# Start-of-attention order of GpSimd query residuals and bias masks, and splitting of the ScalarE query staging in the prompt phase

A Trainium2 kernel in raw Bass, reviewed for correctness before it was run.

## The reference

~~~python
import math
import jax, jax.numpy as jnp
from jax import lax
import numpy as np
D_MODEL = 1024
BATCH = 1
SEQ = 1024
DEPTH = 1
DEC_BATCH = 1
DEC_SEQ = 512
PAST_LEN = 128
HEAD_DIM = 64
NA_HEADS = 8
WG_HEADS = 8
WG_KV_HEADS = 2
WG_GROUP = WG_HEADS // WG_KV_HEADS
NA_WIDTH = NA_HEADS * HEAD_DIM
WG_WIDTH = WG_HEADS * HEAD_DIM
WG_KV_WIDTH = WG_KV_HEADS * HEAD_DIM
MIX_WIDTH = NA_WIDTH + WG_WIDTH
IN_WIDTH = 3 * NA_WIDTH + WG_WIDTH + 2 * WG_KV_WIDTH
D_FF = -(-8 * D_MODEL // (3 * 256)) * 256
GRID_W = 64
NA_WIN_ROWS = 8
NA_WIN_COLS = 16
N_META = 16
WINDOW = 128
BLOCK = 128
T5_BUCKETS = 32
T5_MAX_DIST = 128
EPS = 1e-6
NEG_INF = -1e30
SPLITS = (NA_WIDTH, 2 * NA_WIDTH, 3 * NA_WIDTH, 3 * NA_WIDTH + WG_WIDTH,
          3 * NA_WIDTH + WG_WIDTH + WG_KV_WIDTH)
kernel_name = "hybrid_na_swa_encoder"
def _rmsnorm(x, g):
    xf = x.astype(jnp.float32)
    y = xf * lax.rsqrt(jnp.mean(xf * xf, axis=-1, keepdims=True) + EPS)
    return (y * g.astype(jnp.float32)).astype(x.dtype)
def _t5_bucket(rel):
    half = T5_BUCKETS // 2
    max_exact = half // 2
    ret = jnp.where(rel > 0, half, 0)
    n = jnp.abs(rel)
    nf = jnp.maximum(n, 1).astype(jnp.float32)
    large = max_exact + (jnp.log(nf / max_exact) / math.log(T5_MAX_DIST / max_exact)
                         * (half - max_exact)).astype(jnp.int32)
    large = jnp.minimum(large, half - 1)
    return ret + jnp.where(n < max_exact, n, large)
def _softmax_with_sink(logits, sink):
    s = jnp.broadcast_to(sink, logits.shape[:-1] + (1,))
    p = jax.nn.softmax(jnp.concatenate([logits, s], axis=-1), axis=-1)
    return p[..., :-1]
def _neighbourhood_attn(q, k, v, rpb):
    B, L = q.shape[0], q.shape[1]
    N = L - N_META
    rows = N // GRID_W
    wr = min(NA_WIN_ROWS, rows)
    wc = NA_WIN_COLS
    scale = HEAD_DIM ** -0.5
    qm, km, vm = q[:, :N_META], k[:, :N_META], v[:, :N_META]
    qg = q[:, N_META:].reshape(B, rows, GRID_W, NA_HEADS, HEAD_DIM)
    kg = k[:, N_META:].reshape(B, rows, GRID_W, NA_HEADS, HEAD_DIM)
    vg = v[:, N_META:].reshape(B, rows, GRID_W, NA_HEADS, HEAD_DIM)
    row_start = jnp.clip(jnp.arange(rows) - wr // 2, 0, rows - wr)
    cols = jnp.arange(GRID_W)
    col_start = jnp.clip(cols - wc // 2, 0, GRID_W - wc)
    col_idx = col_start[:, None] + jnp.arange(wc)[None, :]
    dcol = col_idx - cols[:, None]
    rpb32 = rpb.astype(jnp.float32)
    def row_fn(r):
        rs = row_start[r]
        q_r = lax.dynamic_index_in_dim(qg, r, axis=1, keepdims=False)
        k_rows = lax.dynamic_slice_in_dim(kg, rs, wr, axis=1)
        v_rows = lax.dynamic_slice_in_dim(vg, rs, wr, axis=1)
        k_win = k_rows[:, :, col_idx]
        v_win = v_rows[:, :, col_idx]
        drow = rs + jnp.arange(wr) - r
        bias = rpb32[:, drow[None, :, None] + NA_WIN_ROWS - 1,
                     dcol[:, None, :] + NA_WIN_COLS - 1]
        s_win = jnp.einsum('bqhd,bwqchd->bhqwc', q_r, k_win).astype(jnp.float32) * scale + bias[None]
        s_meta = jnp.einsum('bqhd,bmhd->bhqm', q_r, km).astype(jnp.float32) * scale
        logits = jnp.concatenate([s_meta, s_win.reshape(B, NA_HEADS, GRID_W, wr * wc)], axis=-1)
        p = jax.nn.softmax(logits, axis=-1).astype(v.dtype)
        p_meta = p[..., :N_META]
        p_win = p[..., N_META:].reshape(B, NA_HEADS, GRID_W, wr, wc)
        return (jnp.einsum('bhqm,bmhd->bqhd', p_meta, vm)
                + jnp.einsum('bhqwc,bwqchd->bqhd', p_win, v_win))
    out = lax.map(row_fn, jnp.arange(rows))
    out = out.transpose(1, 0, 2, 3, 4).reshape(B, N, NA_WIDTH)
    s_m = jnp.einsum('bmhd,bnhd->bhmn', qm, km).astype(jnp.float32) * scale
    p_m = jax.nn.softmax(s_m, axis=-1).astype(v.dtype)
    out_m = jnp.einsum('bhmn,bnhd->bmhd', p_m, vm).reshape(B, N_META, NA_WIDTH)
    return jnp.concatenate([out_m, out], axis=1)
def _windowed_gqa(q, k, v, t5_table, sink):
    B, L = q.shape[0], q.shape[1]
    N = L - N_META
    nblk = N // BLOCK
    scale = HEAD_DIM ** -0.5
    t5 = t5_table.astype(jnp.float32)
    sink_b = sink.astype(jnp.float32).reshape(WG_KV_HEADS, WG_GROUP, 1, 1)
    qm, km, vm = q[:, :N_META], k[:, :N_META], v[:, :N_META]
    qr, kr, vr = q[:, N_META:], k[:, N_META:], v[:, N_META:]
    qb = qr.reshape(B, nblk, BLOCK, WG_KV_HEADS, WG_GROUP, HEAD_DIM)
    pad = ((0, 0), (BLOCK, BLOCK), (0, 0), (0, 0))
    kp = jnp.pad(kr, pad)
    vp = jnp.pad(vr, pad)
    band_idx = jnp.arange(nblk)[:, None] * BLOCK + jnp.arange(3 * BLOCK)[None, :]
    kb = kp[:, band_idx]
    vb = vp[:, band_idx]
    i = jnp.arange(BLOCK)
    j = jnp.arange(3 * BLOCK)
    rel_band = (j[None, :] - BLOCK) - i[:, None]
    s_idx = jnp.arange(nblk)[:, None, None] * BLOCK - BLOCK + j[None, None, :]
    mask = (s_idx >= 0) & (s_idx < N) & (jnp.abs(rel_band)[None] <= WINDOW)
    bias_band = t5[_t5_bucket(rel_band)].transpose(2, 0, 1).reshape(
        WG_KV_HEADS, WG_GROUP, BLOCK, 3 * BLOCK)
    s_band = jnp.einsum('bnihgd,bnjhd->bnhgij', qb, kb).astype(jnp.float32) * scale + bias_band
    s_band = jnp.where(mask[None, :, None, None], s_band, NEG_INF)
    t_pos = jnp.arange(nblk)[:, None] * BLOCK + i[None, :]
    rel_meta = jnp.arange(N_META)[None, None, :] - (N_META + t_pos[:, :, None])
    bias_meta = t5[_t5_bucket(rel_meta)].transpose(0, 3, 1, 2).reshape(
        nblk, WG_KV_HEADS, WG_GROUP, BLOCK, N_META)
    s_meta = jnp.einsum('bnihgd,bmhd->bnhgim', qb, km).astype(jnp.float32) * scale + bias_meta[None]
    p = _softmax_with_sink(jnp.concatenate([s_meta, s_band], axis=-1), sink_b).astype(v.dtype)
    out = (jnp.einsum('bnhgim,bmhd->bnihgd', p[..., :N_META], vm)
           + jnp.einsum('bnhgij,bnjhd->bnihgd', p[..., N_META:], vb))
    out = out.reshape(B, N, WG_WIDTH)
    qmg = qm.reshape(B, N_META, WG_KV_HEADS, WG_GROUP, HEAD_DIM)
    k_mq = jnp.concatenate([km, kr[:, :BLOCK]], axis=1)
    v_mq = jnp.concatenate([vm, vr[:, :BLOCK]], axis=1)
    qpos = jnp.arange(N_META)
    kpos = jnp.arange(N_META + BLOCK)
    rel_m = kpos[None, :] - qpos[:, None]
    mask_m = (kpos[None, :] < N_META) | (jnp.abs(rel_m) <= WINDOW)
    bias_m = t5[_t5_bucket(rel_m)].transpose(2, 0, 1).reshape(
        WG_KV_HEADS, WG_GROUP, N_META, N_META + BLOCK)
    s_m = jnp.einsum('bmhgd,bjhd->bhgmj', qmg, k_mq).astype(jnp.float32) * scale + bias_m
    s_m = jnp.where(mask_m, s_m, NEG_INF)
    p_m = _softmax_with_sink(s_m, sink_b).astype(v.dtype)
    out_m = jnp.einsum('bhgmj,bjhd->bmhgd', p_m, v_mq).reshape(B, N_META, WG_WIDTH)
    return jnp.concatenate([out_m, out], axis=1)
def _layer(x, t5_table, norm1_g, w_in, qn_a_g, kn_a_g, rpb_a, qn_b_g, kn_b_g, sink_b,
           outn_a_g, outn_b_g, w_out, norm2_g, w_gate, w_up, w_down):
    B, L = x.shape[0], x.shape[1]
    h = _rmsnorm(x, norm1_g)
    proj = h @ w_in
    qa, ka, va, qb, kb, vb = jnp.split(proj, SPLITS, axis=-1)
    qa = _rmsnorm(qa.reshape(B, L, NA_HEADS, HEAD_DIM), qn_a_g)
    ka = _rmsnorm(ka.reshape(B, L, NA_HEADS, HEAD_DIM), kn_a_g)
    va = va.reshape(B, L, NA_HEADS, HEAD_DIM)
    qb = _rmsnorm(qb.reshape(B, L, WG_HEADS, HEAD_DIM), qn_b_g)
    kb = _rmsnorm(kb.reshape(B, L, WG_KV_HEADS, HEAD_DIM), kn_b_g)
    vb = vb.reshape(B, L, WG_KV_HEADS, HEAD_DIM)
    oa = _neighbourhood_attn(qa, ka, va, rpb_a)
    ob = _windowed_gqa(qb, kb, vb, t5_table, sink_b)
    mix = jnp.concatenate([_rmsnorm(oa, outn_a_g), _rmsnorm(ob, outn_b_g)], axis=-1)
    x = x + mix @ w_out
    h = _rmsnorm(x, norm2_g)
    x = x + (jax.nn.silu(h @ w_gate) * (h @ w_up)) @ w_down
    return x
def _encode(x, meta_tokens, t5_table, norm1_g, w_in, qn_a_g, kn_a_g, rpb_a, qn_b_g, kn_b_g,
            sink_b, outn_a_g, outn_b_g, w_out, norm2_g, w_gate, w_up, w_down):
    B = x.shape[0]
    meta = jnp.broadcast_to(meta_tokens[None].astype(x.dtype), (B, N_META, x.shape[-1]))
    h = jnp.concatenate([meta, x], axis=1)
    for l in range(DEPTH):
        h = _layer(h, t5_table, norm1_g[l], w_in[l], qn_a_g[l], kn_a_g[l], rpb_a[l],
                   qn_b_g[l], kn_b_g[l], sink_b[l], outn_a_g[l], outn_b_g[l], w_out[l],
                   norm2_g[l], w_gate[l], w_up[l], w_down[l])
    return h[:, N_META:]
def setup_inputs(seed: int = 0) -> dict:
    key = jax.random.key(seed)
    ks = jax.random.split(key, 20)
    f32 = jnp.float32
    def nrm(k, shape, scale):
        return jax.random.normal(k, shape, f32) * scale
    def gain(k, shape):
        return 1.0 + 0.02 * jax.random.normal(k, shape, f32)
    return {
        "x_prompt": nrm(ks[0], (BATCH, SEQ, D_MODEL), 1.0),
        "x_sample": nrm(ks[1], (DEC_BATCH, DEC_SEQ, D_MODEL), 1.0),
        "meta_tokens": nrm(ks[2], (N_META, D_MODEL), 1.0),
        "t5_table": nrm(ks[3], (T5_BUCKETS, WG_HEADS), 0.1),
        "norm1_g": gain(ks[4], (DEPTH, D_MODEL)),
        "w_in": nrm(ks[5], (DEPTH, D_MODEL, IN_WIDTH), D_MODEL ** -0.5),
        "qn_a_g": gain(ks[6], (DEPTH, HEAD_DIM)),
        "kn_a_g": gain(ks[7], (DEPTH, HEAD_DIM)),
        "rpb_a": nrm(ks[8], (DEPTH, NA_HEADS, 2 * NA_WIN_ROWS - 1, 2 * NA_WIN_COLS - 1), 0.1),
        "qn_b_g": gain(ks[9], (DEPTH, HEAD_DIM)),
        "kn_b_g": gain(ks[10], (DEPTH, HEAD_DIM)),
        "sink_b": nrm(ks[11], (DEPTH, WG_HEADS), 0.5),
        "outn_a_g": gain(ks[12], (DEPTH, NA_WIDTH)),
        "outn_b_g": gain(ks[13], (DEPTH, WG_WIDTH)),
        "w_out": nrm(ks[14], (DEPTH, MIX_WIDTH, D_MODEL), MIX_WIDTH ** -0.5),
        "norm2_g": gain(ks[15], (DEPTH, D_MODEL)),
        "w_gate": nrm(ks[16], (DEPTH, D_MODEL, D_FF), D_MODEL ** -0.5),
        "w_up": nrm(ks[17], (DEPTH, D_MODEL, D_FF), D_MODEL ** -0.5),
        "w_down": nrm(ks[18], (DEPTH, D_FF, D_MODEL), D_FF ** -0.5),
    }
def reference(x_prompt, x_sample, meta_tokens, t5_table, norm1_g, w_in, qn_a_g, kn_a_g, rpb_a,
              qn_b_g, kn_b_g, sink_b, outn_a_g, outn_b_g, w_out, norm2_g, w_gate, w_up, w_down):
    y_prompt = _encode(x_prompt, meta_tokens, t5_table, norm1_g, w_in, qn_a_g, kn_a_g, rpb_a,
                       qn_b_g, kn_b_g, sink_b, outn_a_g, outn_b_g, w_out, norm2_g,
                       w_gate, w_up, w_down)
    y_sample = _encode(x_sample, meta_tokens, t5_table, norm1_g, w_in, qn_a_g, kn_a_g, rpb_a,
                       qn_b_g, kn_b_g, sink_b, outn_a_g, outn_b_g, w_out, norm2_g,
                       w_gate, w_up, w_down)
    return (y_prompt, y_sample)
_drawn_inputs = setup_inputs
def setup_inputs(seed=0):
    import zlib
    import numpy as np
    out = dict(_drawn_inputs(seed))
    spreads = {}
    factors = {'qn_a_g': 4.822,
     'kn_a_g': 5.285,
     'qn_b_g': 4.968,
     'kn_b_g': 4.933,
     'sink_b': 8.0,
     'outn_a_g': 15.765,
     'outn_b_g': 15.586,
     'norm2_g': 5.117,
     't5_table': 3.443,
     'rpb_a': 3.094}
    for name, (base, spread) in spreads.items():
        noise = np.random.default_rng([zlib.crc32(name.encode()), seed]).standard_normal(out[name].shape)
        drawn = base * np.exp(spread * noise) if base else spread * noise
        out[name] = __import__('jax').numpy.asarray(drawn.astype(out[name].dtype))
    for name, factor in factors.items():
        out[name] = (out[name] * factor).astype(out[name].dtype)
    return out
~~~

## The kernel before

This version passed the check below.

Parts that the change does not touch are left out, as marked.

~~~python
from contextlib import ExitStack
import numpy as np
import concourse.bass as bass
from concourse import mybir
F32 = mybir.dt.float32
F32R = mybir.dt.float32r
ALU = mybir.AluOpType
ACT = mybir.ActivationFunctionType
P = 128
D = 1024
KT = D // P
SEG = 512
NSEG = 3
NA = 8
HD = 64
META = 16
FF = 2816
NF = FF // P
GRID = 64
SCALE = HD ** -0.5
EPS = 1e-6
WIN = 384
MK = META + 2
KEYS = MK + WIN
SLOTS = NA + 4
SEG_TILES = SEG // P
GEO = {"prompt": (16, 8), "sample": (8, 16)}
NT = {"prompt": 8, "sample": 4}
SEGS = {"prompt": (0, 1), "sample": (2,)}
PAD_A = 32
LEN_A = 800
LEN_BM = 144
LEN_B = 656
REL_M = 271
REL_B = 767
LEN_T5 = REL_M + REL_B
MASKED = -1e30
PHASES = [("prompt", "A"), ("prompt", "B"), ("sample", "A"), ("sample", "B")]
GROUP = 4
RING = 3
# ... lines 41 to 46 left out
def hybrid_encoder_layer(nc, x_prompt, x_sample, meta_tokens, t5_table, norm1_g, w_in, qn_a_g, kn_a_g,
# ... lines 48 to 52 left out
    BASE, END = 16512, 229344
# ... lines 54 to 182 left out
    line_a_dram = nc.dram_tensor("line_a_dram", [6, NA, LEN_A], F32, kind="Internal").ap()
    line_b_dram = nc.dram_tensor("line_b_dram", [3, NA, LEN_B], F32, kind="Internal").ap()
    table_a = nc.dram_tensor("table_a", [2, 3, NA, P, WIN], F32, kind="Internal").ap()
    table_b = nc.dram_tensor("table_b", [3, NA, P, KEYS], F32, kind="Internal").ap()
    y_dram = nc.dram_tensor("y_dram", [8, P, D], F32, kind="Internal").ap()
    rt_dram = nc.dram_tensor("rt_dram", [16, 16, P], F32, kind="Internal").ap()
    with ExitStack() as ctx:
        bank = [ctx.enter_context(nc.psum_tensor(f"bank{i}", [P, 512], F32)) for i in range(8)]
        def sem(name):
            return ctx.enter_context(nc.semaphore(name))
# ... lines 193 to 317 left out
        def product(pe, out, lhs, rhs, start, stop):
            pe.matmul(out, lhs[0], rhs[0], start=start, stop=False, skip_group_check=True)
            pe.matmul(out, lhs[0], rhs[1], start=False, stop=False, skip_group_check=True)
            return pe.matmul(out, lhs[1], rhs[0], start=False, stop=stop, skip_group_check=True)
        def f32(ap):
            return ap.bitcast(F32)
        END_OF = {}
# ... lines 325 to 327 left out
        def norm_tiles(g):
            first = 0 if g == 0 else 5 + 4 * (g - 1)
            src = x_of["sample"] if g == 2 else x_of["prompt"]
            t0 = 0 if g == 2 else g * SEG
            tiles = [(first + i, P, i * P, src[t0 + i * P:t0 + (i + 1) * P, :]) for i in range(4)]
# ... lines 333 to 363 left out
        def v_dests(g, kind, i):
            c = 8 if kind == "kvb" else i * 2
            out = []
            if kind == "kvb":
                t0 = 0 if g == 2 else 4 * g
                parts = [(bank[6], 0, P, t0)]
            elif g == 2:
                parts = [(bank[6], 0, P, 0)]
            else:
                parts = [(bank[6 + j], 64 * g, 64, 4 * j) for j in range(2)]
            for b, p0, rows, t0 in parts:
                src = b[0:rows, :].rearrange("p (t f) -> p t f", f=P)
                dst = vhl[p0:p0 + rows, t0:t0 + 4, bass.ds(c, 2), :]
# ... lines 377 to 379 left out
        def k_parts(g, kind, i):
# ... lines 381 to 385 left out
            for u0, w, k, c0 in spans:
                for e in range(2):
                    own = slice(64 * e, 64 * e + 64)
                    src = rt[own, u0:u0 + w].rearrange("p (o c) -> p o c", o=1)
                    for half in ((e,) if kind == "kv" else (e, 1 - e)):
# ... lines 391 to 396 left out
        HEADS = [(a, p, hh) for a in range(4) for p in range(4) for hh in range(2)]
        TILES = {"prompt": (0, 128), "sample": (128, 192)}
        HEADS_OF = {"prompt": (0, 16), "sample": (16, 32)}
# ... lines 400 to 404 left out
        class Head:
            def __init__(self, h):
# ... lines 407 to 410 left out
                self.rows, self.cols = GEO[self.seq]
                self.first, self.end = first_tile(h), first_tile(h + 1)
                deep = self.seq == "sample"
                self.ahead = 2 if deep else 1
                self.qs = qs[self.seq][h % (4 if deep else 2)]
                self.q_free = first_tile(max(h - (3 if deep else 1), 16 if deep else 0))
# ... lines 417 to 421 left out
                self.o_banks = 4 + 2 * self.hh if not deep else 4 + 2 * self.hh + h // 2 % 2
                self.own = slice(64 * self.hh, 64 * self.hh + 64)
                self.other = slice(64 - 64 * self.hh, P - 64 * self.hh)
                self.chunk = self.p if self.group == "A" else self.p + 4
                self.v_col = (self.p * 2 + self.hh) * HD if self.group == "A" else (self.p // 2) * HD + 512
            def q_parts(self):
                out = []
                for j, g in enumerate(SEGS[self.seq]):
# ... lines 430 to 450 left out
            def bias_kind(self, k, n):
                if self.seq == "sample" and self.h % 3 == 2:
                    return spare[:, k, SEG:SEG + n]
                b = bias[self.hh if self.seq == "prompt" else self.h % 3]
                return b[:, k * KEYS:k * KEYS + n]
            def bias_rows(self, k):
                if self.seq == "sample" and self.h % 2:
                    return spare[:, 3 + k, SEG:SEG + WIN]
                return bias_rows[:, k, :]
# ... lines 460 to 473 left out
            def rinv_q(self):
                c = self.h // 2 % 2 * self.nt * P if self.seq == "sample" else 0
                return rinv_q[:, c:c + self.nt * P]
            def scale_parts(self):
# ... lines 478 to 498 left out
        def pair_beside(m, seq):
            for pair in range(HEADS_OF[seq][0] // 2, HEADS_OF[seq][1] // 2):
                if first_tile(2 * pair + 2) + 2 == m:
                    return pair
            return None
        def mix_tile(i, slot):
            flat = qm[:, :, :, :].rearrange("p g k c -> p g (k c)")
# ... lines 506 to 509 left out
        PASS = NF // 2
        LAST = NSEG * PASS
        def cycles(eng, body):
            for g in range(NSEG):
                body(PASS * g, g, 0)
                body(PASS * g + 1, g, 1)
                with eng.Fori(PASS * g + 2, PASS * g + PASS - 1) as c:
                    body(c, g, None)
                body(PASS * g + PASS - 1, g, PASS - 1)
        X, Y, Z, W = (bank[i][:, 0:2 * P] for i in (0, 1, 2, 3))
        SLOT_BANK = (X, Y, Z, X, W, Z, W)
        SLOT_FRESH = (0, 1, 2, 4, 5)
        A21_OR_S2, S1 = (bank[i][:, :].rearrange("p (k c) -> p k c", c=P) for i in (7, 6))
        S_NEEDED = {1: 4, 2: 3, 4: 2, 5: 4}
        ST_POOL = (0, 3, 4, 5, 6)
        T_NEEDED = {1: 4, 2: 4, 4: 6, 6: 8}
# ... lines 526 to 537 left out
        ORDER = ((1, 1), (0, 1), (1, 0))
        DOWN_BANK = (bank[4], bank[5])
# ... lines 540 to 545 left out
        def _(sp):
# ... lines 547 to 563 left out
            def lay_out_a0(c):
                R, W = GEO["prompt"]
# ... lines 566 to 589 left out
            with nc.allow_non_contiguous_dma("bias rows of 31 and per-head gains"):
# ... lines 591 to 610 left out
                for q, seq in enumerate(("prompt", "sample")):
                    R, W = GEO[seq]
                    nt = NT[seq]
                    for k in range(3):
                        t = (0, 1, nt - 1)[k]
                        shift = (base_of_tile(t, nt) - t) * W
                        if seq == "sample":
                            c0, n = -15, 31
                        else:
# ... lines 620 to 637 left out
            def bias_load(h):
                H = Head(h)
# ... lines 640 to 654 left out
            def double_q(h):
                H = Head(h)
                sp.wait_ge(q_hi, h + 1)
                sp.dma_start(f32(H.qs[0][H.other, :]), f32(H.qs[0][H.own, :])).then_inc(q_dup[H.hh], 16)
            def store_sums(pair):
# ... lines 660 to 662 left out
            def spread_sums(pair):
                H = Head(2 * pair)
# ... lines 665 to 670 left out
            def lay_out_a1(c):
                R, W = GEO["sample"]
# ... lines 673 to 676 left out
            def attention_first(seq):
                first = HEADS_OF[seq][0]
                sp.wait_ge(w_lo, 36 if seq == "prompt" else 54)
                sp.dma_start(mask_a[:, :, :], c_mask_a[first // 16]).then_inc(att_const, 16)
                bias_load(first)
            def attention_loads(seq):
                first, end = HEADS_OF[seq]
                ahead = Head(first).ahead
                if ahead == 2:
                    bias_load(first + 1)
                    double_q(first + 2)
                for h in range(first, end):
                    if h + ahead < end:
                        bias_load(h + ahead)
                    if first < h < end - ahead:
                        double_q(h + ahead)
                    if h < 16:
                        lay_out_a1(h)
# ... lines 695 to 700 left out
                    if h in (25, 27):
                        sp.wait_ge(bias_ready, 24)
                        wo_load(0 if h == 25 else 1)
                if seq == "prompt":
                    sp.wait_ge(scored, first_tile(end - 1))
                    norm_first(2, (0, 1), 2)
                store_sums(end // 2 - 1)
                if seq == "prompt":
                    sp.wait_ge(scored, first_tile(end))
                    norm_first(2, (2,), 2)
                spread_sums(end // 2 - 1)
            sp.wait_ge(w_lo, 18)
            first_weights(1)
            norm_rest(1)
            phase_end(sp, END_OF["norm1"])
            weight_loads(1)
            attention_first("prompt")
            phase_end(sp, END_OF["proj1"])
            attention_loads("prompt")
            sp.wait_ge(o_done, TILES["prompt"][1] // GROUP)
            first_weights(2)
            norm_rest(2)
            phase_end(sp, END_OF["norm2"])
            weight_loads(2)
            attention_first("sample")
            phase_end(sp, END_OF["proj2"])
            attention_loads("sample")
            gate_cols = w_gate[0].rearrange("(k p) c -> p k c", p=P)
            up_cols = w_up[0].rearrange("(k p) c -> p k c", p=P)
# ... lines 730 to 734 left out
            def out_tile(t):
                return y_of["prompt"][t * P:(t + 1) * P, :] if t < 8 else y_of["sample"][(t - 8) * P:(t - 7) * P, :]
            def store_y(g):
                for t in range(4):
# ... lines 739 to 744 left out
            def ffn_cycle(c, g, q):
# ... lines 746 to 759 left out
                if q == 0 and g == 0:
# ... lines 761 to 763 left out
                    ffn_down(0)
            sp.wait_ge(o_done, TILES["sample"][1] // GROUP)
            for k in range(4, KT):
                if k == 6:
                    sp.wait_ge(o_scaled, 16)
                wo_load(k)
            sp.dma_start(g2[:, :], norm2_g.broadcast_to((P, D))).then_inc(g2_in, 16)
            x_tiles = [x_of[q].rearrange("(t p) d -> p t d", p=P) for q in ("prompt", "sample")]
            sp.wait_ge(wo_lo, 2)
            sp.dma_start(y[:, 0:4, :], x_tiles[0][:, 0:4, :]).then_inc(y_in[0], 16)
# ... lines 774 to 789 left out
        def _(pool):
# ... lines 791 to 805 left out
            def lower_q(h):
                H = Head(h)
                pool.wait_ge(q_hi, h + 1)
                for src, hi, lo in H.q_parts():
                    op = pool.tensor_tensor(lo, src, f32(hi), ALU.subtract)
                op.then_inc(q_lo, 1)
                pool.wait_ge(q_lo, h + 1)
            def masks(h):
                H = Head(h)
# ... lines 815 to 818 left out
                    sinks = sink[:, H.p * 2 + H.hh:H.p * 2 + H.hh + 1]
                    for k in range(3):
                        b_ = H.bias_kind(k, MK)
                        pool.tensor_copy(b_[:, META:META + 1], sinks)
                        op = pool.memset(b_[:, META + 1:MK], MASKED)
                    op.then_inc(bias_ready, 1)
                    return
                for t in (0, 1, H.nt - 1):
                    k, n = kind_of_tile(t, H.nt), len(blocks_of_tile(t, H.nt))
                    b_ = H.bias_of(t)[:, MK:].rearrange("p (k r c) -> p k r c", k=n, c=H.cols)
                    r_ = H.bias_rows(k).rearrange("p (r k c) -> p k r c", k=3, c=H.cols)[:, 0:n]
                    m_ = mask_a[:, k, :].rearrange("p (k r c) -> p k r c", k=3, c=H.cols)[:, 0:n]
                    op = pool.tensor_tensor(b_, r_, m_, ALU.add)
                op.then_inc(bias_ready, 1)
            def meta_values(h):
                H = Head(h)
                wait(pool, o_done, H.bd_free // GROUP)
                for j, src in enumerate((vmh, vml)):
                    v = f32(src[:, H.v_col:H.v_col + HD]).rearrange("p (o d) -> p o d", o=1)
                    own = block[:, GROUP * j:GROUP * j + GROUP].rearrange("p (t o) -> p t o", o=1)
                    op = pool.tensor_tensor(H.bd[:, j], v.broadcast_to((P, GROUP, HD)),
                                            own.broadcast_to((P, GROUP, HD)), ALU.mult)
                op.then_inc(vm_ready, 1)
            def scale_pair(pair):
                pool.wait_ge(rt_spread[pair % 2], 32 * (pair // 2 + 1))
                pool.wait_ge(o_out, first_tile(2 * pair + 2) // GROUP)
                for o, r_ in Head(2 * pair).scale_parts():
                    op = pool.tensor_tensor(o, o, r_, ALU.mult)
                op.then_inc(o_scaled, 1)
            def mix_lo(i, slot):
                waits_apart(pool, (ms_hi, i * 2 + slot + 1))
                pool.tensor_tensor(msl[slot][:, :, :], mix_tile(i, slot), f32(msh[slot][:, :, :]),
                                   ALU.subtract).then_inc(ms_lo, 1)
            def keep_meta(g):
                pool.wait_ge(expd, GROUP * g + GROUP)
                wait(pool, m_turned, g - 1)
                first = GROUP * (g % 2)
                pool.tensor_copy(pmeta[:, g % 2, :].rearrange("p (t m) -> p t m", m=META),
                                 logit[:, first:first + GROUP, 0:META]).then_inc(meta_kept, 1)
            def attention(seq):
                first, end = HEADS_OF[seq]
                ahead = Head(first).ahead
                for h in range(first, first + ahead + 1):
                    lower_q(h)
                pool.wait_ge(att_const, 16 * (first // 16 + 1))
                for h in range(first, first + ahead):
                    masks(h)
                meta_values(first)
                for h in range(first, end):
                    H = Head(h)
                    if h > first:
                        keep_meta(H.first // GROUP - 1)
                    if h + ahead < end:
                        masks(h + ahead)
                    if first < h < end - ahead:
                        pool.wait_ge(bias_ready, h + ahead + 1)
                        lower_q(h + ahead)
                    if H.nt > GROUP:
                        keep_meta(H.first // GROUP)
                    if h + 1 < end:
                        meta_values(h + 1)
                    if h % 2 == 1 and h // 2 - ahead >= first // 2:
                        scale_pair(h // 2 - ahead)
                keep_meta(first_tile(end) // GROUP - 1)
                for pair in range(end // 2 - ahead, end // 2):
                    if seq == "sample" and pair == end // 2 - 1:
                        for slot in range(2):
                            mix_lo(0, slot)
                    scale_pair(pair)
            for g in (0, 1):
                project(g)
            attention("prompt")
            project(2)
            attention("sample")
            with pool.Fori(1, 6) as i:
                for slot in range(2):
                    mix_lo(i, slot)
            def standing_low(n, raw, i):
                pool.wait_ge(st_hi, n * 7 + i + 1)
                pool.tensor_tensor(stl[:, i, :, :], standing(raw, i), f32(sth[:, i, :, :]), ALU.subtract
                                   ).then_inc(st_lo_pool, 1)
            def down_low(c):
                for j in range(2):
                    pool.wait_ge(down_hi, c * 2 + j + 1)
                    pool.tensor_tensor(dl[j][:, :], draw[j][:, :], f32(dh[j][:, :]), ALU.subtract).then_inc(down_lo, 1)
            def ffn_cycle(c, g, q):
                if q != 0 or g:
                    down_low(c - 1)
                for i in ST_POOL:
                    standing_low(c * 2 + 1, uraw, i)
# ... lines 909 to 918 left out
        def _(act):
# ... lines 920 to 927 left out
            def norm(g):
# ... lines 929 to 943 left out
                phase_end(act, END_OF[f"norm{g}"])
            def weight_hi(g, it, slot, free):
                act.wait_ge(w_in_sem[slot], 16 * (9 * g + it + 1))
                if free:
                    act.wait_ge(mm_done, 18 * g + it * 2 + slot - 1)
                act.activation(wh[slot][:, :, :], wraw[slot][:, :, :], ACT.Copy).then_inc(w_hi, 1)
            def project(g):
                sq, rt = sq_of[g // 2], rt_of[g // 2]
                def body(it, kind, i):
# ... lines 953 to 960 left out
                    for slot in range(2):
                        us = units(g, kind, slot)
                        if kind != "kvb":
                            weight_hi(g, it + 1, slot, True)
                        else:
                            act.wait_ge(mm_done, 18 * g + it * 2 + slot + 1)
                        wait(act, normed, j0 - 1 if kind == "q" and slot == 0 and not isinstance(i, int) else j0)
                        if slot in normed_slots:
                            for u0, w, b, _ in us:
                                act.activation(raw[slot][:, u0:u0 + w], b[:, 0:w], ACT.Copy)
                                op = act.activation(sq[slot][:, u0:u0 + w], b[:, 0:w], ACT.Square)
                            op.then_inc(squared, 1)
                        else:
                            wait(act, v_turned, v_number(g, kind, i))
                            n = SEG // len(us)
                            for j, (_, _, b, _) in enumerate(us):
                                src, dst = b[:, 0:n], raw[1][:, j * n:(j + 1) * n]
                                if kind == "kv":
                                    W, rows = (16 if g == 2 else 8), n // GRID
                                    src = src.rearrange("p (r t c) -> p t r c", r=rows, c=W)
                                    dst = raw[1][:, 0:SEG].rearrange("p (t r c) -> p t r c", r=8, c=W)
                                    dst = dst[:, :, j * rows:(j + 1) * rows, :]
                                op = act.activation(dst, src, ACT.Copy)
                            if g == 0:
                                src = us[1][2][:, n:n + META].rearrange("p (o c) -> p o c", o=1)
                                op = act.activation(vtm[:, :].rearrange("p (o c) -> p o c", o=8),
                                                    src.broadcast_to((P, 8, META)), ACT.Copy)
                            op.then_inc(v_copied, 1)
                    for slot in normed_slots:
                        act.wait_ge(mean_done, j0 + slot + 1)
                        if kind != "q":
                            wait(act, k_lo, v_number(g, kind, i))
                        for u0, w, _, mb in units(g, kind, slot):
                            op = act.activation(rt[slot][:, u0:u0 + w], mb[:, 0:w], ACT.Sqrt, bias=eps[:, :])
                        op.then_inc(root_done, 1)
                    if kind != "q":
                        act.wait_ge(v_turned, v_number(g, kind, i) + 1)
                        for src, hi, _ in v_dests(g, kind, i):
                            op = act.activation(hi, src, ACT.Copy)
                        if g == 0:
                            c = 4 * P if kind == "kvb" else i * P
                            op = act.activation(vmh[:, bass.ds(c, P)], bank[5][:, 0:P], ACT.Copy)
                        op.then_inc(v_hi, 1)
                        act.wait_ge(normed, j0 + 1)
                        for x, hi, _, _ in k_parts(g, kind, i):
                            op = act.activation(hi, x, ACT.Copy)
                        op.then_inc(k_hi, 1)
                pairs(act, body)
                if g:
                    phase_end(act, END_OF[f"proj{g}"])
            def stage_q(h, free):
                H = Head(h)
                if free:
                    act.wait_ge(scored, H.q_free)
                for src, hi, _ in H.q_parts():
                    op = act.activation(hi, src, ACT.Copy)
                op.then_inc(q_hi, 1)
            def exponent(n):
                h, t = where(n)
                x = logit[:, n % (2 * GROUP), 0:Head(h).width(t)]
                act.wait_ge(maxed, n + 1)
                act.activation(x, x, ACT.Exp, bias=negm[:, h % 2, t:t + 1], scale=-1.0,
                               accum_out=lsum[:, h % 2, t:t + 1]).then_inc(expd, 1)
            def raise_p(n):
                h, t = where(n)
                k = len(blocks_of_tile(t, Head(h).nt))
                act.wait_ge(p_turned, n + 1)
                wait(act, pv_done, n // 2 - RING + 1)
                act.activation(turned_to(pth, n), bank[2 + n % 2][:, 0:k * P].rearrange("p (k c) -> p k c", c=P),
                               ACT.Copy).then_inc(p_hi, 1)
            def raise_meta(g):
                act.wait_ge(m_turned, g + 1)
                act.wait_ge(p_turned, min(GROUP * g + 6, 128 if g < 32 else 192))
                wait(act, o_done, g - 1)
                act.activation(pmhl[0:64, g % 2, :], bank[3][0:64, WIN:WIN + P], ACT.Copy).then_inc(m_hi, 1)
            def copy_out(g):
                h, t = where(g * GROUP)
                act.wait_ge(o_done, g + 1)
                for src, dst in Head(h).o_parts(t // GROUP, 1):
                    op = act.activation(dst, src, ACT.Copy)
                op.then_inc(o_half, 1)
            def attention(seq):
                first, end = HEADS_OF[seq]
                n0, n1 = TILES[seq]
                ahead = Head(first).ahead
                for h in range(first, first + ahead + 1):
                    stage_q(h, False)
                for n in range(n0, n1 + 8):
                    if n < n1:
                        exponent(n)
                    pair = pair_beside(n - 1, seq)
                    if pair is not None:
                        rows = 2 * Head(2 * pair).nt
                        act.wait_ge(rt_turned, pair + 1)
                        act.wait_ge(p_turned, min(n, n1))
                        wait(act, rt_stored, 16 * pair)
                        act.activation(rt_sb[0:rows, :], bank[2][0:rows, WIN:WIN + P], ACT.Copy
                                       ).then_inc(rt_out, 1)
                    if n % GROUP == 2 and n0 <= n - 6 < n1:
                        raise_meta((n - 6) // GROUP)
                    if n0 <= n - 1 < n1:
                        raise_p(n - 1)
                    if n % GROUP == 3 and n0 <= n - 11 < n1:
                        copy_out((n - 11) // GROUP)
                    if n < n1:
                        h, t = where(n)
                        if t == 2 and first < h < end - ahead:
                            stage_q(h + ahead, True)
            act.wait_ge(eps_ready, 1)
            norm(0)
            project(0)
            norm(1)
            project(1)
            attention("prompt")
            norm(2)
            project(2)
            attention("sample")
            def mix_split(i, slot, first=False):
                if not first:
                    act.wait_ge(mix_mm, (i - 1) * 4 + slot * 2 + 2)
                act.activation(msh[slot][:, :, :], mix_tile(i, slot), ACT.Copy).then_inc(ms_hi, 1)
            def group_square(i, slot, first=False):
                if not first or slot:
                    waits_apart(act, (o_sum, i * 2 + slot))
                act.activation(osq[:, :, :], mix_tile(i, slot), ACT.Square).then_inc(o_sq, 1)
            def group_root(i, slot, first=False):
                act.wait_ge(o_ss, i * 2 + slot + 1)
                if not first:
                    act.wait_ge(mix_add, (i - 1) * 4 + slot * 2 + 2)
                act.activation(group_rms[slot][:, :], bank[6][:, 0:2], ACT.Sqrt, bias=eps[:, :], scale=2.0 / D
                               ).then_inc(o_root, 1)
            def mix_group(i, slot, first=False):
                group_square(i, slot, first)
                group_root(i, slot, first)
            def mix_ss(i, slot, first=False):
                tile_ = i * 2 + slot
                act.wait_ge(mix_add, i * 4 + slot * 2 + 2)
                if not first:
                    act.wait_ge(y_root, tile_)
                act.activation(junk2[:, :], y[:, bass.ds(tile_, 1), :].rearrange("p o c -> p (o c)"), ACT.Square,
                               accum_out=ssq[:, bass.ds(tile_, 1)]).then_inc(y_ss, 1)
                act.wait_ge(y_ss, tile_ + 1)
                act.activation(rms[:, bass.ds(tile_, 1)], ssq[:, bass.ds(tile_, 1)], ACT.Sqrt, bias=eps[:, :],
                               scale=1.0 / D).then_inc(y_root, 1)
            def mix_out(i, slot):
                for b in range(2):
                    act.wait_ge(turned2, i * 4 + slot * 2 + b + 1)
                    act.activation(mix_tile(i, slot)[:, 4 * b:4 * b + 4, :],
                                   bank[4 + b][:, :].rearrange("p (k c) -> p k c", c=P), ACT.Copy
                                   ).then_inc(turned2_out, 1)
            act.wait_ge(o_scaled, 8)
            mix_split(0, 0, True)
            for k in range(KT):
                if k == 2:
                    mix_split(0, 1, True)
                act.wait_ge(wo_in[k], 16)
                act.activation(woh[:, k, :], wo_raw(k), ACT.Copy, scale=out_gain[:, k:k + 1]).then_inc(wo_hi, 1)
            for slot in range(2):
                mix_group(0, slot, True)
            for slot in range(2):
                mix_split(1, slot)
# ... lines 1122 to 1222 left out
        def _(dve):
# ... lines 1224 to 1226 left out
            def line_sums():
                dve.wait_ge(const_in, 16 * 13)
                for j in (0, 2):
                    dve.tensor_scalar(gains[:, j:j + 1], gains[:, j:j + 1], SCALE, None, ALU.mult)
                for k, c0 in enumerate(range(0, LEN_T5, 512)):
                    n = min(512, LEN_T5 - c0)
# ... lines 1233 to 1243 left out
            def norm(g):
                tiles = norm_tiles(g)
                def evac(m, rows, c0):
                    for b in range(2):
                        dve.wait_ge(turned_hi, 2 * m + b + 1)
                        src = bank[2 * (m % 2) + b][:, 0:4 * rows].rearrange("p (k c) -> p k c", c=rows)
                        sl = (slice(None), slice(4 * b, 4 * b + 4), slice(c0, c0 + rows))
                        if g == 2 and b == 1 and c0 == 0:
                            dve.wait_ge(o_scaled, 8)
# ... lines 1253 to 1262 left out
            def project(g):
                sq, rt = sq_of[g // 2], rt_of[g // 2]
                def body(it, kind, i):
# ... lines 1266 to 1286 left out
                    if kind != "q":
                        dve.wait_ge(v_hi, v_number(g, kind, i) + 1)
                        for src, hi, lo in v_dests(g, kind, i):
                            op = dve.tensor_tensor(lo, src, f32(hi), ALU.subtract)
                        if g == 0:
                            c = 4 * P if kind == "kvb" else i * P
# ... lines 1293 to 1302 left out
            def highest(n):
                h, t = where(n)
                H = Head(h)
# ... lines 1306 to 1326 left out
            def attention(seq):
# ... lines 1328 to 1332 left out
                for h in (first, first + 1):
                    H = Head(h)
                    dve.wait_ge(q_hi, h + 1)
                    dve.tensor_copy(H.qs[0][H.other, :], H.qs[0][H.own, :]).then_inc(q_twin, 1)
                for h in range(first, first + Head(first).ahead + 1):
                    for k in range(3):
                        b_ = Head(h).bias_kind(k, MK)
                        dve.memset(b_[:, 0:META], 0.0)
                        op = dve.memset(b_[:, META:MK], MASKED)
                op.then_inc(b_zero, 1)
                dve.wait_ge(b_zero, 1 if seq == "prompt" else 2)
                for n in range(n0, n1 + 9):
                    if n < n1:
# ... lines 1346 to 1362 left out
            for g in (0, 1):
                norm(g)
                project(g)
            attention("prompt")
            norm(2)
            project(2)
            attention("sample")
            for k in range(KT):
                dve.wait_ge(wo_hi, k + 1)
# ... lines 1372 to 1403 left out
            def mixed(i, before):
                for slot in range(2):
                    group_sums(i, slot)
                    group_inverses(i, slot)
                    if before is None and slot == 0:
                        dve.wait_ge(y_in[0], 16)
                        dve.wait_ge(g2_in, 16)
                    for half in range(2):
                        mix_adds(i, slot, half)
                    if before is not None:
                        normed2(before, slot, isinstance(before, int))
            mixed(0, None)
            mixed(1, 0)
            for part in (1, 2):
# ... lines 1418 to 1434 left out
            def token_sum(g, n):
                i, piece = n // 2, slice(n % 2 * 2, n % 2 * 2 + 2)
                t = [t_[:, piece, :] for t_ in tsum[g]]
                if i in (1, 3):
# ... lines 1439 to 1465 left out
            def act_low(c, j):
                dve.wait_ge(act_hi, c * 2 + j + 1)
                dve.tensor_tensor(actl[:, j, :], act_f[:, j, :], f32(acth[:, j, :]), ALU.subtract).then_inc(act_lo, 1)
            def add_down(c, g, q, t, then=None):
                for half in range(2):
                    if g and q == 1 and half == 0:
# ... lines 1472 to 1474 left out
                    dve.tensor_tensor(yt, DOWN_BANK[half][:, :], yt, ALU.add).then_inc(y_add, 1)
                    if then is not None:
                        then(2 * t + half)
            def ffn_cycle(c, g, q):
# ... lines 1479 to 1562 left out
            for t in range(4):
                add_down(LAST - 1, NSEG - 1, None, t)
        @blk.tensor
        def _(pe):
            pe.wait_ge(ident_in, 16)
            def line_products():
                pe.wait_ge(const_in, 16 * 13)
                pe.wait_ge(t5_in, 16 * 3)
                for k, c0 in enumerate(range(0, LEN_T5, 512)):
                    n = min(512, LEN_T5 - c0)
                    pe.matmul(bank[5 + k][0:NA, 0:n], t5_sb[:, :], bucket[:, c0:c0 + n], start=True, stop=True
                              ).then_inc(line_mm, 1)
            def norm(g):
                if g == 2:
                    pe.wait_ge(o_out, TILES["prompt"][1] // GROUP)
                for m, rows, _, _ in norm_tiles(g):
                    pe.wait_ge(xn_done, m + 1)
# ... lines 1580 to 1639 left out
            def scores(n):
                h, t = where(n)
                H = Head(h)
# ... lines 1643 to 1649 left out
                S = bank[n % 2]
# ... lines 1651 to 1654 left out
                pe.matmul(S[:, 0:MK], q[0], met, start=False, stop=False, skip_group_check=True)
                pe.matmul(S[:, 0:MK], q[1], met, start=False, stop=True, skip_group_check=True).then_inc(scored, 1)
            def turn(n, c):
                return pe.transpose(bank[2 + n % 2][:, c * P:(c + 1) * P],
# ... lines 1659 to 1666 left out
            def values(duo, b, i, fresh):
                h, t = where(2 * duo)
                H = Head(h)
# ... lines 1670 to 1676 left out
            def meta_products(g):
                h, t = where(g * GROUP)
                H = Head(h)
# ... lines 1680 to 1687 left out
            def attention(seq):
                n0, n1 = TILES[seq]
                pe.wait_ge(q_zero, 1 if seq == "prompt" else 2)
                for n in range(n0 - 1, n1 + 5):
                    if n + 1 < n1:
# ... lines 1693 to 1739 left out
            def mix(i, first, before, last=False):
                for slot in range(2):
# ... lines 1742 to 1744 left out
                    if first and slot == 0:
                        pe.wait_ge(o_out, TILES["sample"][1] // GROUP)
                    for half in range(2):
                        c = slice(half * 512, half * 512 + 512)
# ... lines 1749 to 1838 left out
def shape_constants():
# ... lines 1840 to 1845 left out
    for q, seq in enumerate(("prompt", "sample")):
        R, W = GEO[seq]
# ... lines 1848 to 1870 left out
_INS = ["x_prompt", "x_sample", "meta_tokens", "t5_table", "norm1_g", "w_in", "qn_a_g", "kn_a_g", "rpb_a",
        "qn_b_g", "kn_b_g", "sink_b", "outn_a_g", "outn_b_g", "w_out", "norm2_g", "w_gate", "w_up", "w_down"]
_OUTS = [(1, 1024, 1024), (1, 512, 1024)]
def kernel(**inputs):
# ... lines 1875 to 1882 left out
    for name, a in arrays.items():
        args.append(nc.dram_tensor(name, a.shape, mybir.dt.from_np(a.dtype), kind="ExternalInput").ap())
    for i, shape in enumerate(_OUTS):
        args.append(nc.dram_tensor(f"out_{i}", shape, F32, kind="ExternalOutput").ap())
# ... lines 1887 to 1890 left out
~~~

## The change

The change shortens the start of each attention phase and smooths ScalarE's load inside the prompt phase. GpSimd now lowers only the first head's query, builds that head's bias mask at once, and interleaves the remaining residuals with the remaining masks, so the first scores can get their bias sooner. On ScalarE the two query pieces of a prompt head are copied in two neighbouring tile steps (t = 1 and t = 2) instead of both at t = 2. `q_hi` is still raised once per head, with the last piece.

~~~diff
--- before.py
+++ after.py
@@ -857,13 +857,13 @@
                                  logit[:, first:first + GROUP, 0:META]).then_inc(meta_kept, 1)
             def attention(seq):
                 first, end = HEADS_OF[seq]
                 ahead = Head(first).ahead
-                for h in range(first, first + ahead + 1):
-                    lower_q(h)
+                lower_q(first)
                 pool.wait_ge(att_const, 16 * (first // 16 + 1))
                 for h in range(first, first + ahead):
                     masks(h)
+                    lower_q(h + 1)
                 meta_values(first)
                 for h in range(first, end):
                     H = Head(h)
                     if h > first:
@@ -1007,15 +1007,16 @@
                         op.then_inc(k_hi, 1)
                 pairs(act, body)
                 if g:
                     phase_end(act, END_OF[f"proj{g}"])
-            def stage_q(h, free):
+            def stage_q(h, free, parts=slice(None)):
                 H = Head(h)
                 if free:
                     act.wait_ge(scored, H.q_free)
-                for src, hi, _ in H.q_parts():
+                for src, hi, _ in H.q_parts()[parts]:
                     op = act.activation(hi, src, ACT.Copy)
-                op.then_inc(q_hi, 1)
+                if parts.stop is None:
+                    op.then_inc(q_hi, 1)
             def exponent(n):
                 h, t = where(n)
                 x = logit[:, n % (2 * GROUP), 0:Head(h).width(t)]
                 act.wait_ge(maxed, n + 1)
@@ -1063,10 +1064,15 @@
                     if n % GROUP == 3 and n0 <= n - 11 < n1:
                         copy_out((n - 11) // GROUP)
                     if n < n1:
                         h, t = where(n)
-                        if t == 2 and first < h < end - ahead:
-                            stage_q(h + ahead, True)
+                        if first < h < end - ahead:
+                            if seq == "sample" and t == 2:
+                                stage_q(h + ahead, True)
+                            if seq == "prompt" and t == 1:
+                                stage_q(h + ahead, True, slice(0, 1))
+                            if seq == "prompt" and t == 2:
+                                stage_q(h + ahead, True, slice(1, None))
             act.wait_ge(eps_ready, 1)
             norm(0)
             project(0)
             norm(1)
~~~

## The check

The check is the build for the chip, then a run in the instruction-level simulator with its race detector on. The run must end, and the outputs must be finite and agree with the reference within bounds. The ways it can end:

A. it passes
B. a data race: two accesses to the same memory (SBUF, PSUM or DRAM) that nothing orders, a PSUM bank conflict among them
C. a semaphore race: a wait that different increments can meet, or an increment or clear that is not ordered with a wait and can change what the wait sees
D. deadlock or hang: instructions wait on each other for ever, whether the build finds the cycle, the simulator stops, or the run times out
E. NaN or inf turns up in an output or on the way
F. wrong values: finite, but they differ from the reference by more than the check allows
G. a read of memory that was never written or still holds another tile's data, or an access out of bounds
H. the build refuses the kernel: no space, an operand or instruction that the hardware rules do not allow, or a check of the builder such as low-precision accumulation
I. the chip stops the program with an error

## The review, before the run

**Split staging: overwriting qs (highest risk).** In the prompt phase, step t = 1 of head h now writes the first piece of head h+1 into `qs["prompt"][(h+1) % 2]`. The last user of that buffer was head h-1.
- `q_free` for target h+1 is `first_tile(max(h, 0))` = 8h, so all eight tiles of head h-1 must be scored.
- Both pieces call `stage_q(..., True, ...)`, so both run `act.wait_ge(scored, H.q_free)`.
- At t = 1, `exponent(n)` has already waited for `maxed` 8h+2, which lies beyond score 8h+2. The wait is met and cannot stall.
- Other users of the old buffer are `lower_q(h-1)`, the DMA of `double_q(h-1)` and DVE's twin copies for heads 0 and 1. Scoring consumes what they produce, so they should precede `scored`. The wait lines in `scores` are not shown, but the old t = 2 write relied on the same `q_free`.

Moving from t = 2 to t = 1 therefore takes away no ordering.

**Split staging: publishing.** `slice(0, 1).stop` is 1, so the first piece does not increment. `slice(1, None).stop` and `slice(None).stop` are None, so those calls do.
- Prompt: heads 0 and 1 up front, then targets 2 to 15 from h = 1 to 14, which is 16 increments.
- Sample: heads 16 to 18 up front, then targets 19 to 31, which is 16 more.

The total stays 32, so `wait_ge(q_hi, h + 1)` keeps its meaning. The increment sits on a later ScalarE activation than the first piece. The old code already let the second activation publish both.

**Number of pieces.** `q_parts` loops over `SEGS["prompt"] = (0, 1)`, hence at least two pieces. `slice(1, None)` is not empty and `op` is bound. The sample path still takes the whole list.

**Source reuse in qm.** Output copies go into the same storage as the queries. `copy_out(0)` runs at n = 11, after `exponent(11)`. Twelve tiles are scored by then, including some of head 1, so its residual is finished. In the sample phase group 32 is copied at n = 139, when head 18 is already being scored. Delaying `lower_q(first+1)` and `lower_q(first+2)` stays safe.

**GpSimd counts.** Prompt (ahead = 1) gives lower 0, mask 0, lower 1. Sample (ahead = 2) gives lower 16, mask 16, lower 17, mask 17, lower 18. The heads are those of the old loops, and the increments of `q_lo` and `bias_ready` stay in head order. Each `pool.wait_ge(q_lo, h + 1)` meets its own increment.

**Masks starting earlier.** `masks(first)` no longer follows `stage_q(first+1)`. It still follows `lower_q(first)`, whose `q_hi` wait puts it after ScalarE's `phase_end` for the projection, because `stage_q(first)` comes later in ScalarE's program. Masks touch bias, bias rows, mask and spare columns. Residuals touch qm and qs. No shown line makes these overlap.

**The missing bias_ready wait.** The steady loop has `pool.wait_ge(bias_ready, h + ahead + 1)` before `lower_q`; the new prologue has none between `masks(h)` and `lower_q(h + 1)`. This is the place that deserves the least trust, since its purpose is not visible. The old prologue lowered these heads before any mask, so no consumer could take `q_lo` as proof of `bias_ready` for them. The new order only strengthens that relation.

**Deadlock.** `masks(16)` and `masks(17)` need SP's loads. SP issues `bias_load(17)` before `double_q(18)`, which waits only on `q_hi` 19. ScalarE raises that with three unconditional stages. SP's visible waits never name `q_lo`. TensorE needs `q_lo` 18 only at tile 132, and the masks ahead of it need no score from this phase. DVE's prologue waits on `q_hi`, not on later residuals. No cycle was found.

**PSUM, shapes, numerics.** Banks, operand shapes and arithmetic are unchanged. Only the issue order moves, and both query pieces are written before any read.

Chances: A 91%, B 3%, C 1%, D 2%, E 0.5%, F 1%, G 0.5%, H 0.5%, I 0.5%.

Forecast: A.

## The result

The version failed with a data race.

~~~text
RaceCondition: Serialization hazard (Pool instruction with Q7 core 4 reading SBUF partitions 64-79 then Pool instruction with Q7 core 0 reading SBUF partitions 64-79): the earlier instruction is Pool instruction #47 and engine Pool is only synchronized with Pool instructions through #44 when the current instruction issues; two Q7 cores both reading, or both writing, the same 16 SBUF partitions at the same time can corrupt data and hang the Pool engine (seen on trn2 hardware). Make the Pool engine wait for the earlier instruction's completion before it issues the current one.
Earlier instruction:
I-1065 :  PL TensorTensor out=[dt.float32@bias0_114_set+822:[[1078, 128], [1, 256]]] in=[dt.float32@bias_rows_116_set+768:[[1152, 128], [8, 2], [24, 16], [1, 8]], dt.float32@mask_a_117_set+768:[[1152, 128], [1, 256]]] op=AluOpType.add  update:S[bias_ready]++1
Current instruction:
I-1067 :  PL TensorTensor wait:S[q_hi]>=2 out=[dt.float32r@qs_p1l_109_set+65536:[[1024, 64], [128, 8], [1, 64]]] in=[dt.float32@qm_61_set+786432:[[12288, 64], [8, 8], [64, 8], [1, 8]], dt.float32@qs_p1h_108_set+65536:[[1024, 64], [128, 8], [1, 64]]] op=AluOpType.subtract 
~~~

## The repair

A later version passed the same check. Against the failing version:

~~~diff
--- before.py
+++ after.py
@@ -856,18 +856,19 @@
                 pool.tensor_copy(pmeta[:, g % 2, :].rearrange("p (t m) -> p t m", m=META),
                                  logit[:, first:first + GROUP, 0:META]).then_inc(meta_kept, 1)
             def attention(seq):
                 first, end = HEADS_OF[seq]
                 ahead = Head(first).ahead
                 lower_q(first)
                 pool.wait_ge(att_const, 16 * (first // 16 + 1))
                 for h in range(first, first + ahead):
                     masks(h)
+                    pool.wait_ge(bias_ready, h + 1)
                     lower_q(h + 1)
                 meta_values(first)
                 for h in range(first, end):
                     H = Head(h)
                     if h > first:
                         keep_meta(H.first // GROUP - 1)
                     if h + ahead < end:
                         masks(h + ahead)
                     if first < h < end - ahead:
~~~

## Why

**The two instructions.** The earlier one, I-1065, is the last add of `masks(0)`.
- Its output `bias0_114_set+822` is 2 × `KEYS` + `MK` = 804 + 18, so k = 2. That is the last trip of `for t in (0, 1, H.nt - 1)`.
- It covers all 128 partitions and carries the increment from `op.then_inc(bias_ready, 1)`.

The current one, I-1067, is the first subtract of `lower_q(1)`.
- It waits for `q_hi` >= 2, which is `h + 1` with h = 1.
- Its output offset is 65536 = 64 rows of 1024, and its `qm` input offset is 786432 = 64 rows of 12288. It therefore covers 64 partitions from partition 64, the odd head's `own` half.

**Why they clash.** No byte is shared. I-1065 reads `bias_rows` and `mask_a`, and I-1067 reads `qm` and `qs`. The clash is over partitions. By the message, core 4 reads partitions 64-79 in the 128-partition add, while core 0 reads the same ones in the subtract. The cores thus appear to be dealt out from the instruction's start partition, so an odd head's residual shifts the mapping by four cores. A core that has finished its share of I-1065 can begin I-1067 while another core still reads the same 16 partitions.

**Why nothing orders them.** `lower_q` ends in `pool.wait_ge(q_lo, h + 1)`, a wait by GpSimd on its own increment. After `lower_q(0)` that covers everything up to its last subtract. The three adds of `masks(0)` follow. If they are #45 to #47, the message's "only synchronized with Pool instructions through #44" is exactly that wait.

The new prologue then goes from `masks(h)` directly to `lower_q(h + 1)`. The only wait there is on `q_hi`, which ScalarE raises and which says nothing about GpSimd's own progress.

The old prologue lowered all its heads before any mask, and each `lower_q` closed with its own `q_lo` wait. The steady loop, which does go from masks to residual, has `pool.wait_ge(bias_ready, h + ahead + 1)` between them. The change copied the loop's order into the prologue without that wait.

**The repair.** Its single line, `pool.wait_ge(bias_ready, h + 1)` between `masks(h)` and `lower_q(h + 1)`, is the cure. In the lines shown only `masks` raises `bias_ready`, once per head and in head order. The value h + 1 is thus reached by the last instruction of `masks(h)`, at its completion. GpSimd really stalls until all cores have finished, as the message asks, so this does more than silence the check.

The repaired version keeps the interleaved prologue and the whole ScalarE split with `parts`, and it passes. Neither the split nor the earlier start of the masks was at fault.

**Not settled.** In the sample phase, `masks(16)` followed by `lower_q(17)` has the same shape and should have failed too, but the run stopped before it. `masks(17)` followed by `lower_q(18)` writes an even head's half, which starts at partition 0; if the cores are dealt out as inferred above, its mapping agrees with the masks', so the wait there may not be needed. Neither was run alone. That #44 is the last subtract of `lower_q(0)` is a count over lines partly left out.

## On a chip

The tool message says that two Q7 cores both reading, or both writing, the same 16 partitions at once can corrupt data and hang the Pool engine, and that this was seen on trn2 hardware. The Trainium skill's GPSIMD Engine Reference supports the missing order: successive Pool instructions are no barrier between the cores, and each core goes on when its own share is done. That page describes harm only for stale reads of another core's writes, and it does not state a mapping that shifts with the start partition, so the read-against-read harm and the shifted mapping rest on the message, and no run on a chip of this kernel is shown.

## The review in hindsight

The review found the right place. It named the missing `bias_ready` wait as deserving the least trust, then closed it with "The new order only strengthens that relation." That treats the wait as something for consumers of `q_lo` on other engines. The steady loop shows otherwise: GpSimd itself waits on a semaphore that, in the lines shown, only GpSimd's `masks` raises, directly before its own `lower_q`. A wait by an engine on its own increment holds that engine until the instruction that raises it has completed.

The second slip is to stop at "Masks touch bias, bias rows, mask and spare columns. Residuals touch qm and qs. No shown line makes these overlap." That is right about the bytes, but it assumed that a hazard needs shared bytes. The code showed that masks span 128 partitions while an odd head's residual starts at partition 64 through `own`, and that every `lower_q` closes with a self-wait on `q_lo`. In the shown lines of the old `attention`, a self-wait on `q_lo` or `bias_ready` stood at each change between residuals and masks, and the new prologue had none after `masks(h)`. That "its purpose is not visible" should have kept the suspicion open; B received only 3%.

The exact Q7 rule, two cores merely reading the same partitions, became explicit only in the tool message. The checks of the ScalarE split held up: the repaired version keeps it and passes.

## What to carry to other kernels

When GpSimd instructions are reordered, compare the partition range of each one with those of all earlier GpSimd instructions not yet covered by a wait, not only the bytes they touch. If two overlapping ranges, both read or both written, start at different partitions, as 64 after 0 here, different Q7 cores can meet on the same 16 partitions, and a wait on the earlier instruction's completion or an explicit drain is needed between them. A wait by an engine on its own semaphore is a serialisation point: when a loop's order is copied into a prologue, that wait should come along unless something else is shown to give the same order.
